# A change to a kernel

A Trainium2 kernel in raw Bass. Each change is traced through the code before it is run; then its result is given, and at the end why.

## The inputs

From the reference program:

~~~python
D_MODEL = 1024
BATCH = 1
SEQ = 512
DEPTH = 1
ATTN_HEADS = 8
HEAD_DIM = 64
ATTN_WIDTH = ATTN_HEADS * HEAD_DIM
CONV_GROUPS = 8
CONV_CH = D_MODEL - ATTN_WIDTH
MIX_WIDTH = ATTN_WIDTH + CONV_CH
IN_COLS = 3 * ATTN_WIDTH + 2 * CONV_CH
CONV_KERNEL = 31
MOBA_BLOCK = 256
MOBA_TOPK = 3
Q_CHUNK = 128
NUM_BUCKETS = 32
MAX_DISTANCE = 128
D_FF = -(-8 * D_MODEL // (3 * 256)) * 256
RMS_EPS = 1e-6
LN_EPS = 1e-5
NEG_INF = -1e30
ATTN_SCALE = HEAD_DIM ** -0.5
DEPTH_2 = 2
ROT_DIM = HEAD_DIM // 4
ROPE_THETA = 500000.0
Q_BLOCK = 128
EPS = 1e-6
FOX_HEADS = D_MODEL // (2 * HEAD_DIM)
FOX_WIDTH = FOX_HEADS * HEAD_DIM
FOX_FGATE_BIAS = 3.0
DIFF_V_DIM = 2 * HEAD_DIM
DIFF_HEADS = D_MODEL // (2 * DIFF_V_DIM)
DIFF_WIDTH = DIFF_HEADS * DIFF_V_DIM
DSA_HEADS = D_MODEL // (2 * HEAD_DIM)
DSA_NOPE = HEAD_DIM - ROT_DIM
DSA_WIDTH = DSA_HEADS * HEAD_DIM
DSA_KV_RANK = 128
IDX_HEADS = 4
IDX_DIM = 64
IDX_TOPK_MAX = 256
SB_HEADS = D_MODEL // (2 * HEAD_DIM)
D_FF_2 = 2816
def setup_inputs(seed=0):
    out = dict(first_inputs(seed))
    for name, value in second_inputs(seed + 1).items():
        if name != "x":
            out[name + "_2"] = value
    return out
def setup_inputs(seed=0):
    import zlib
    import numpy as np
    out = dict(_drawn_inputs(seed))
    spreads = {}
    factors = {'mix_norm_g': 3.44,
     'conv_ln_g': 2.782,
     'ffn_norm_g': 3.068,
     'ffn_norm_2': 2.965,
     'final_norm_2': 8.077,
     'ev_fgate_b_2': 26.624,
     'ev_subln_2': 4.281,
     'od_kv_norm_2': 8.0,
     'ffn_conv_b_2': 2.908}
    for name, (base, spread) in spreads.items():
        noise = np.random.default_rng([zlib.crc32(name.encode()), seed]).standard_normal(out[name].shape)
        drawn = base * np.exp(spread * noise) if base else spread * noise
        out[name] = __import__('jax').numpy.asarray(drawn.astype(out[name].dtype))
    for name, factor in factors.items():
        out[name] = (out[name] * factor).astype(out[name].dtype)
    return out
~~~

## The kernel

This version passes the check below. Parts that the changes do not touch are left out, as marked.

~~~python
# ... lines 1 to 4 stand in the diff
from concourse import mybir
F32 = mybir.dt.float32
F32R = mybir.dt.float32r
BF16 = mybir.dt.bfloat16
I32 = mybir.dt.int32
ALU = mybir.AluOpType
ACT = mybir.ActivationFunctionType
AX = mybir.AxisListType
P = 128
S = 512
D = 1024
DC = D // P
HD = 64
HEADS = 8
FF = 2816
FC = FF // P
# ... lines 21 to 24 left out
IDXH = 4
TOPK = min(256, S // 4)
DIFFH = 4
SCALE = HD ** -0.5
# ... lines 29 to 31 left out
LN_EPS = 1e-5
LAM_INIT = 0.8 - 0.6 * math.exp(-0.3 * 0)
MAGIC = 12582912.0
# ... lines 35 to 41 stand in the diff
    BASE[_name], PAIR[_name] = _n, _o
    _n += _k
    _o += 4 if _name.startswith("down") else _k
NSLAB = _n
# ... lines 46 to 69 left out
QKV = {"in1": 0, "in2": 6, "in3": 19}
# ... lines 71 to 100 left out
UNITS = plan_units()
AHEAD = 3
def filler_steps():
    plan, step = {}, 0
    for i in range(-AHEAD, 24):
        count = 2 if i < 21 or i == 23 else 3
        plan[i] = [(6 + (step + k) // 8, (step + k) % 8) for k in range(count)]
        step += count
# ... lines 109 to 115 stand in the diff
LATER = {26: 0, 27: 1, 28: 2, 30: 3}
def runs_of(t):
    return [UNITS[t][i:i + 16] for i in range(0, len(UNITS[t]), 16)]
SEMS = (
    "consts", "add0", "pos_in", "bias_in", "rows_out", "bias_out", "fg_out", "nc_in",
    "whi", "wlo", "slab",
    "sq", "sums", "root", "rstd", "u",
    "ahi", "alo", "x",
    "gains", "sq3", "acc", "acc2", "acc3", "afree", "r23_act", "r23_dve", "rtok_mm", "rtok", "evg", "ev",
    "lin", "fconv", "fstep", "silu", "h", "hhi", "hlo",
    "pad", "glu_g", "glu", "taps", "ln_sum", "ln_act", "ln_dve", "brow_mm", "brow_ev", "masks",
# ... lines 127 to 133 stand in the diff
)
def build(nc, weights, vectors, x_in, positions, bias_rows, buckets, uk, uv,
          squares, ramp, out):
    ctx = ExitStack()
    decay_dram = nc.dram_tensor("decay_rows_scratch", (HEADS, S), F32, kind="Internal").ap()
    rows_dram = nc.dram_tensor("bias_rows_scratch", (HEADS, 640), F32, kind="Internal").ap()
    with ctx:
        def sb(name, shape, dt=F32):
            return ctx.enter_context(nc.sbuf_tensor(name, shape, dt))
# ... lines 143 to 146 left out
        raw = sb("raw", [P, 2, 2048])
        w_hi = sb("w_hi", [P, 2, 2048], F32R)
        w_lo = sb("w_lo", [P, 2, 2048], F32R)
        tmp = sb("tmp", [P, 6, S])
# ... lines 151 to 163 left out
        def area(*wanted):
            with ExitStack() as here:
                return [here.enter_context(nc.sbuf_tensor(n, s, d)) for n, s, d in wanted]
# ... lines 167 to 177 left out
        ring3, pT3, qk3, v3, ckv, v4, wuk, wuv, iwq, score, selm, max8 = area(
            *[(n + "3", s, d) for n, s, d in common],
            ("qk3", [P, 16, S], F32), ("v3", [P, QT, 512], F32), ("ckv", [P, S], F32),
            ("v4", [P, QT, 512], F32), ("wuk", [RANK, 4, P], F32), ("wuv", [P, 512], F32), ("iwq", [P, QT, IDXH], F32),
# ... lines 182 to 184 left out
        RING = {1: ring1, 2: ring2, 3: ring3}
        PT = {1: pT1, 2: pT2, 3: pT3}
        QK = {1: qk1, 2: qk2, 3: qk3}
# ... lines 188 to 195 stand in the diff
        def lane_rows(lane):
            return slice(HD * lane, HD * lane + HD)
        def lane_ring(u, lane):
            return RING[u.t][:, (2 * u.n + lane) % 8, 0:u.w]
        def lane_scores(u, lane):
            pair = 0 if shared(u) else u.n % 2
            return ps[:, 2 * pair + lane, 0:u.w]
# ... lines 203 to 211 left out
        sem = {name: ctx.enter_context(nc.semaphore("s_" + name)) for name in SEMS}
        landed = [ctx.enter_context(nc.semaphore(f"s_landed{j}")) for j in range(2)]
# ... lines 214 to 219 left out
        def _(sp):
            sp.dma_start(vec[:, :], vectors).then_inc(sem["consts"], 16)
            sp.dma_start(sq_f[:, :, :], squares[:, :, :]).then_inc(sem["consts"], 16)
            for c in range(0, DC, 2):
                sp.dma_start(xT[:, c, :], x_in[c]).then_inc(s_x[c], 16)
            for n in range(2):
                sp.dma_start(raw[:, n, :], weights[n]).then_inc(landed[n], 16)
            with sp.Fori(0, NSLAB // 2 - 1) as i:
# ... lines 228 to 233 stand in the diff
            sp.wait_ge(s_out, 16 * DC)
        @block.gpsimd
        def _(pool):
            def wait(name, value):
                pool.wait_ge(sem[name], value)
# ... lines 239 to 249 left out
            def add_squares(k):
                for c in range(1, DC):
                    wait("sq", DC * NORM[k] + c + 1)
# ... lines 253 to 257 left out
            for c in range(1, 6):
                for squares_in, first, total, name in (("sq", 0, 3, "acc2"), ("sq3", 2, 5, "acc3")):
# ... lines 260 to 263 left out
                    nc.gpsimd.tensor_tensor(tmp[:, total, :], tmp[:, first if c == 1 else total, :],
                                            tmp[:, first + step * (c % 2), :], ALU.add).then_inc(sem[name], 1)
# ... lines 266 to 268 left out
            for h in range(HEADS):
                row = bass.AP(tensor=decay_dram.tensor, offset=h * S, ap=[[0, P], [1, S]])
                pool.dma_start(ncb[:, h, :], row).then_inc(sem["nc_in"], 16)
            wait("nc_in", 16 * HEADS)
            wait("cq_ev", 1)
            for u in runs_of(2)[1]:
# ... lines 275 to 283 left out
                nc.gpsimd.tensor_tensor(own, own, tri_b.unsqueeze(1).to_broadcast([P, 2, P]), ALU.add
                                        ).then_inc(sem["dec"], 1)
            add_squares(4)
            add_squares(5)
# ... lines 288 to 294 stand in the diff
        @block.tensor
        def _(pe):
            def wait(name, value):
                pe.wait_ge(sem[name], value)
            def slab_waits(n, o):
                wait("wlo", n + 1)
# ... lines 301 to 327 left out
            def project(name, j, fill=None, halves=(0, 1), tokens=False):
                n, o = BASE[name] + j, PAIR[name] + j
                slab_waits(n, o)
                bank = 2 * (o % 2)
                if tokens:
                    last = token_major(n % 2, bank)
                else:
                    last = feature_major(n % 2, bank, a_hi, a_lo, 0, DC, True, True, fill, halves)
                last.then_inc(sem["slab"], 1)
# ... lines 337 to 363 left out
                    last.then_inc(sem["slab"], 1)
# ... lines 365 to 379 left out
                        pe.wait_ge(sem["wlo"], i * 2 + (n + 1))
                        pe.wait_ge(sem[free], i * 2 + (value + j))
                        feature_major(n % 2, 2 * (o % 2), a_hi, a_lo, 0, DC, True, True
                                      ).then_inc(sem["slab"], 1)
# ... lines 384 to 387 left out
            def ffn_down(name, f, k):
                for p in range(4):
                    k0 = 0
                    for t, nk in enumerate(DOWN_K):
                        n = BASE[name] + 3 * p + t
                        o = PAIR[name] + p
                        wait("wlo", n + 1)
                        if t == 0:
                            wait(*BANK_FREE[o - 2])
                        fill = (lambda c: wait("hlo", FC * f + c + 1)) if p == 0 else None
                        feature_major(n % 2, 2 * (o % 2), h_hi, h_lo, k0, nk, t == 0, t == 2,
                                      fill).then_inc(sem["slab"], 1)
# ... lines 400 to 406 left out
            def scores(u):
# ... lines 408 to 410 left out
                elif u.n >= 2:
                    wait("taken", 2 * (u.n - 1))
                if u.kind == "diff" and u.first:
                    wait("rope", 5 + u.p)
                if u.kind == "fox" and u.first and u.p % 2 == 0:
                    wait("qkv", QKV["in2"] + (9 if u.p == 0 else 12))
                if u.t == 2 and u.n == ALONE:
                    wait("qkv", QKV["in2"] + 13)
# ... lines 419 to 429 stand in the diff
                        qq, kk = qk3[f, 4 + u.p, q], qk3[f, KEYS[u.p], 0:u.w]
                    else:
                        c = 8 if u.kind in ("diff", "sb") else 0
                        qq, kk = QK[u.t][f, c + u.p, q], QK[u.t][f, c + 4 + u.p, 0:u.w]
                    m = pe.matmul(lane_scores(u, lane), qq, kk, start=True, stop=u.kind != "sb")
                    if u.kind != "sb":
                        m.then_inc(sem["sc"], 1)
                if u.kind == "sb":
                    for lane in range(2):
                        pe.matmul(lane_scores(u, lane)[:, u.w - P:u.w], ident_b[:, :], causal[:, 385:513],
                                  start=False, stop=True).then_inc(sem["sc"], 1)
# ... lines 441 to 452 left out
            def values(u):
# ... lines 454 to 456 left out
                if u.t == 2 and u.first and u.p % 2 == 0:
                    j = {"diff": (6, 7), "fox": (10, 13)}[u.kind][u.p // 2]
                    wait("qkv", QKV["in2"] + j)
# ... lines 460 to 462 left out
                if u.kind == "sb" and u.m == 0:
                    wait("dv", 5)
                    wait("k_ev", 4)
# ... lines 466 to 480 left out
            def expand_values(t):
                if t == 0:
                    pe.wait_ge(sem["l3_in"], 32)
                    wait("kv_dve", 2)
                    wait("lg_relu", 12)
                if t >= 2:
                    wait("v_ev", t - 1)
                pe.matmul(ps[:, 6 + t % 2, :], ckv[:, t * P:(t + 1) * P], wuv[:, :], start=True, stop=True
                          ).then_inc(sem["v_mm"], 1)
            def expand_keys(p):
                if p < 2:
                    wait("v_ev", p + 3)
                else:
                    wait("k_ev", p - 1)
                pe.matmul(ps[:, 6 + p % 2, :], wuk[:, p, :], ckv[:, :], start=True, stop=True
                          ).then_inc(sem["k_mm"], 1)
            def filler(name, j, step):
# ... lines 498 to 504 stand in the diff
                    t, dst = step // 2, ps[:, 2 + step // 4, (step // 2 % 2) * 256:(step // 2 % 2) * 256 + 256]
                    for k in range(step % 2 * 4, step % 2 * 4 + 4):
                        c = k * 256
# ... lines 508 to 511 left out
                if step == 7:
                    last.then_inc(sem["slab"], 1)
            def attend(run, steps={}):
                n, kind = len(run), run[0].kind
                for i in range(-AHEAD, n + 4):
                    if i + AHEAD < n:
                        scores(run[i + AHEAD])
                    for j, step in steps.get(i, ()):
                        filler(f"in{run[0].t}", j, step)
                    if 0 <= i < n:
                        turn(run[i])
                    if 1 <= i <= n:
                        values(run[i - 1])
                    if 0 <= i - 3 < n and run[i - 3].last and run[i - 3].kind == "diff":
                        h = run[i - 3].p
                        wait("df_sq", h + 1)
                        if i < n and run[i].kind != "diff":
                            wait("pt", 2 * run[i].n + 2)
                        if h:
                            wait("df_ln", h)
                        pe.matmul(ps[:, BT + 1, :], ones, tmp[:, 0, :], start=True, stop=True
                                  ).then_inc(sem["df_sum"], 1)
# ... lines 534 to 588 left out
            def latent():
                wait("kv_sq", 1)
                wait("rtok", 2)
                pe.matmul(ps[:, 6, :], ones, tmp[:, 2, :], start=True, stop=True).then_inc(sem["kv_sum"], 1)
            def index_logits(b):
                for h in range(IDXH):
                    g = (QT - 1 - b) * IDXH + h
                    if g >= IDXH:
                        wait("lg_relu", g - IDXH + 1)
                    elif h == IDXH - 1:
                        wait("kv_root", 1)
                    f = slice(HD * (h % 2), HD * (h % 2) + HD)
                    pe.matmul(ps[:, LOGIT_BANK[h], 0:P * (b + 1)], qk3[f, 2 + h // 2, b * P:(b + 1) * P],
                              qk3[f, 1, 0:P * (b + 1)], start=True, stop=True).then_inc(sem["lg_mm"], 1)
            project("in3", 0, in_fill("norm5"))
            late_sum(5)
            project("in3", 1)
            wait("rstd", ROOT[5])
            token_rows(tmp[:, 5, :])
            wait("qkv", QKV["in3"] + 1)
# ... lines 609 to 634 stand in the diff
            out_proj("out3", "att3")
            ffn_up("up3", "norm6", 6)
            ffn_down("down3", 2, 7)
        @block.scalar
        def _(act):
            A = nc.scalar
            def wait(name, value):
                act.wait_ge(sem[name], value)
            def split(n):
                if n >= NSLAB:
                    return
                act.wait_ge(landed[n % 2], 16 * (n // 2 + 1))
                if n >= 2:
                    wait("slab", n - 1)
                A.copy(w_hi[:, n % 2, :], raw[:, n % 2, :]).then_inc(sem["whi"], 1)
            def squares_of(k, c):
# ... lines 651 to 660 left out
                A.activation(tmp[:, c % 2, :], xT[:, c, :], ACT.Square).then_inc(sem["sq"], 1)
# ... lines 662 to 707 left out
                A.activation(tmp[:, c % 2, :], xT[:, c, :], ACT.Square).then_inc(sem["sq"], 1)
# ... lines 709 to 739 left out
                        act.wait_ge(sem["slab"], i * 2 + (n + 1))
# ... lines 741 to 746 left out
            def ffn_conv(name, f):
                cols = COL["ffn2" if f == 1 else "ffn3"]
                with act.Fori(0, FC // 2) as i:
                    act.preload_act_table_set("silu_and_others")
                    for j in range(2):
                        n, before = BASE[name] + j, FC * (f - 1) + j
                        act.wait_ge(sem["slab"], i * 2 + (n + 1))
                        act.wait_ge(landed[n % 2], i * 16 + 16 * ((n + 2) // 2 + 1))
                        A.copy(w_hi[:, n % 2, :], raw[:, n % 2, :]).then_inc(sem["whi"], 1)
                        for g in (1, 0):
                            if g:
                                act.wait_ge(sem["evg"], i * 2 + (FC * f + j + 1))
                                act.wait_ge(sem["hlo"], i * 2 + (FC * f + j - 1))
                            else:
                                act.wait_ge(sem["ev"], i * 2 + (FC * f + j + 1))
                                act.wait_ge(sem["h"], i * 2 + (FC * f + j))
# ... lines 763 to 768 left out
                        act.wait_ge(sem["h"], i * 2 + (FC * f + j + 1))
                        A.copy(h_hi[:, i * 2 + j, :], tmp[:, 3 + j, :]).then_inc(sem["hhi"], 1)
            def exps(u):
                for lane in range(2):
                    slot = (2 * u.n + lane) % 8
                    wait("taken", 2 * u.n + lane + 1)
                    e = lane_ring(u, lane)
                    A.activation(e, e, ACT.Exp, bias=stat[:, slot, 0:1], scale=-1.0,
                                 accum_out=stat[:, slot, 1:2]).then_inc(sem["ex"], 1)
            def sticks(u):
                if u.n >= 4:
                    wait("tr", 2 * (u.n - 4) + 2)
                for lane in range(2):
                    wait("sc", 2 * u.n + lane + 1)
                    A.activation(lane_ring(u, lane), lane_scores(u, lane), ACT.Sigmoid, scale=-1.0
                                 ).then_inc(sem["taken"], 1)
            def move(u):
                if u.n >= 2:
                    wait("pv", u.n - 1)
                if u.kind == "sb" and u.m == 0:
                    wait("dv", 5)
                for lane in lanes_of(u):
                    diff = u.kind == "diff"
# ... lines 792 to 802 stand in the diff
                                      ).then_inc(sem["rot_odd" if pair % 2 else "rot_even"], 16)
            def out_chunk(u):
                return (4 if u.kind in ("diff", "sb") else 0) + u.p
            def attend(run, filled={}, spare=lambda i: None):
                n, kind = len(run), run[0].kind
                ends = {i: u for i, u in enumerate(run) if u.last}
                for i in range(-AHEAD, n + 6):
# ... lines 810 to 829 left out
                    if u is not None:
                        if u.kind == "fox" and u.p == 0:
                            wait("slab", BASE["in2"] + 13)
# ... lines 833 to 865 left out
            for j in range(10):
# ... lines 867 to 876 left out
                if j >= 4:
                    wait("slab", n + 1)
                    bank = ps[:, 2 * (o % 2):2 * (o % 2) + 2, :]
                    if j < 8:
                        A.activation(qk1[:, 2 * (j - 4):2 * (j - 4) + 2, :], bank, ACT.Copy,
                                     scale=SCALE if j < 6 else 1.0).then_inc(sem["qkv"], 1)
                    else:
                        A.copy(v1[:, :, 256 * (j - 8):256 * (j - 7)], bank.rearrange(
                            "p b (t c) -> p (b t) c", c=256)).then_inc(sem["qkv"], 1)
            act.preload_act_table_set("natural_log_exp_and_others")
            attend(runs_of(1)[0], spare=lambda i: split(BASE["out1"] + 1) if i == -1 else None)
            for c in range(4):
                wait("ln_dve", c + 1)
                A.activation(tmp[:, c, :], cacc[:, c, :], ACT.Square).then_inc(sem["ln_act"], 1)
# ... lines 891 to 907 left out
            for j in range(6):
                split(BASE["in2"] + j + 2)
                if j == 0:
# ... lines 911 to 915 left out
                    A.activation(fg[:, 1, :], fg[:, 1, :], ACT.Ln, bias=vec[0:HEADS, COL["one"]:COL["one"] + 1]
                                 ).then_inc(sem["fg_act"], 1)
                    wait("partners", 1)
# ... lines 919 to 956 stand in the diff
                        elif h == IDXH - 1:
# ... lines 958 to 967 stand in the diff
            out_phase("down3", 7)
            root(7)
        @block.vector
        def _(dve):
            Vv = nc.vector
            def wait(name, value):
                dve.wait_ge(sem[name], value)
            def split(n):
                if n >= NSLAB:
                    return
                wait("whi", n + 1)
                Vv.tensor_tensor(w_lo[:, n % 2, :], raw[:, n % 2, :], w_hi[:, n % 2, :].bitcast(F32),
                                 ALU.subtract).then_inc(sem["wlo"], 1)
# ... lines 981 to 984 left out
            def normed(k, name):
                split(0)
                wait("rstd", ROOT[k])
                for c in range(DC + 1):
                    if c < DC:
                        if c >= 2:
                            wait("alo", LOWS[name] + c - 1)
                        Vv.scalar_tensor_tensor(out=tmp[:, 2 + c % 2, :], in0=xT[:, c, :],
                                                scalar=col("gain", DC * k + c), in1=tmp[:, 5, :],
                                                op0=ALU.mult, op1=ALU.mult).then_inc(sem["u"], 1)
# ... lines 995 to 1002 left out
            def out_phase(name):
                per = 3 if name.startswith("down") else 1
                for p in range(4):
                    for t in range(per):
                        n = BASE[name] + per * p + t
                        if t == per - 1:
                            wait("slab", n + 1)
                            bank = 2 * ((PAIR[name] + p) % 2)
# ... lines 1011 to 1063 left out
                        dve.wait_ge(sem["slab"], i * 2 + (n + 1))
# ... lines 1065 to 1067 left out
                                         ALU.subtract).then_inc(sem["wlo"], 1)
# ... lines 1069 to 1080 left out
            def ffn_conv(name, f):
                cols = COL["ffn2" if f == 1 else "ffn3"]
                with dve.Fori(0, FC // 2) as i:
                    for j in range(2):
                        n, o = BASE[name] + j, PAIR[name] + j
                        before = FC * (f - 1) + j
                        dve.wait_ge(sem["slab"], i * 2 + (n + 1))
# ... lines 1088 to 1092 left out
                                         ALU.subtract).then_inc(sem["wlo"], 1)
                        for tap in (1, 0):
                            for g in (1, 0):
# ... lines 1096 to 1101 left out
                                to = tmp[:, 3 + j if g else 2, lag:S]
# ... lines 1103 to 1112 left out
            for lo, hi, n in ((0, 1, 5), (0, 2, 11), (0, 3, 11), (0, 4, 4 * TAPS - 27)):
                for _ in range(n):
                    done = [sum(c == d for d, _ in tap_order) for c in range(4)]
# ... lines 1116 to 1118 left out
            def taps(count):
                for _ in range(count):
# ... lines 1121 to 1125 left out
                    if j == 0:
                        wait("glu", c + 1)
                        Vv.tensor_scalar(cacc[:, c, :], src, col("conv_w", c * TAPS), col("conv_b", c),
                                         ALU.mult, ALU.add).then_inc(sem["taps"], 1)
# ... lines 1130 to 1136 left out
            def move_features(name, j, dst, scale, halves=2, pair=None):
                n, o = BASE[name] + j, PAIR[name] + j
                wait("slab", n + 1)
                bank = 2 * (o % 2 if pair is None else pair)
                rows = (r23[:, :] if name == "in2" else tmp[:, 5, :]).unsqueeze(1).to_broadcast([P, halves, S])
                Vv.scalar_tensor_tensor(out=dst, in0=ps[:, bank:bank + halves, :], scalar=scale, in1=rows,
                                        op0=ALU.mult, op1=ALU.mult).then_inc(sem["qkv"], 1)
            def move_tokens(name, j, v, c0, pair=None):
                n, o = BASE[name] + j, PAIR[name] + j
                wait("slab", n + 1)
                bank = 2 * (o % 2 if pair is None else pair)
# ... lines 1148 to 1157 stand in the diff
                wait("rope_t", r + 1)
                wait("rope_c", r + 1)
                Vv.tensor_tensor(x, x, sc, ALU.add).then_inc(sem["rope"], 1)
            def taken(u):
                if u.n >= 4:
                    wait("tr", 2 * (u.n - 4) + 2)
                if u.kind == "diff" and u.m == 3:
                    wait("rope", 8)
                for lane in range(2):
                    h = 2 * u.p + lane
                    slot = (2 * u.n + lane) % 8
                    dst, src = lane_ring(u, lane), lane_scores(u, lane)
                    wait("sc", 2 * u.n + lane + 1)
# ... lines 1171 to 1180 left out
                    Vv.tensor_tensor_reduce(out=dst, in0=src, in1=mask, scale=-1.0, scalar=3e38, op0=ALU.add,
                                            op1=ALU.min, accum_out=stat[:, slot, 0:1]).then_inc(sem["taken"], 1)
            def sb_left(u):
                for lane in range(2):
                    wait("taken", 2 * u.n + lane + 1)
                    back = lane_ring(u, lane)[:, ::-1]
                    Vv.tensor_tensor_scan(back, back, back, 1.0, ALU.mult, ALU.bypass).then_inc(sem["pr"], 1)
# ... lines 1188 to 1210 left out
            def attend(run, spare=lambda i: None, filled={}):
                n, kind = len(run), run[0].kind
                ends = {i: u for i, u in enumerate(run) if u.last}
                name = f"att{run[0].t}"
                for i in range(-AHEAD, n + 6):
                    a = i + AHEAD
                    if a < n and run[a].kind != "sb":
                        if run[a] is runs_of(3)[1][0]:
                            latent_masks()
                        taken(run[a])
                    if 0 <= a - 1 < n:
                        if run[a - 1].kind == "sb":
                            sb_left(run[a - 1])
                        else:
                            factors(run[a - 1])
                    spare(i)
                    if i - 1 in filled:
                        split(BASE["in2"] + filled[i - 1] + 2)
                    if i in filled:
                        filled_slab(filled[i])
                    u = evicted(run, i)
                    if u is not None:
                        fills[name] += 1
                        c = (4 if u.kind == "sb" else 0) + u.p
                        wait("ahi", FILL[name] + fills[name])
                        Vv.tensor_tensor(a_lo[:, c, :], ps[:, BO + u.group % 2, :],
                                         a_hi[:, c, :].bitcast(F32), ALU.subtract).then_inc(sem["oev"], 1)
                    if i - 5 in ends and ends[i - 5].kind == "diff":
                        u = ends[i - 5]
                        wait("df_root", u.p + 1)
                        Vv.scalar_tensor_tensor(out=qk2[:, 8 + u.p, :], in0=ps[:, BO + u.group % 2, :],
                                                scalar=small[:, 6:7], in1=tmp[:, 0, :], op0=ALU.mult,
                                                op1=ALU.mult).then_inc(sem["oev"], 1)
                    if filled and i in LATER:
                        u = ends[4 * LATER[i] + 3]
                        fills[name] += 1
                        low(4 + u.p, qk2[:, 8 + u.p, :], FILL[name] + fills[name])
# ... lines 1248 to 1338 left out
            Vv.memset(ring2[:, 6:8, :], 0.0).then_inc(sem["partners"], 1)
            for j in range(6):
                n, o = BASE["in2"] + j, PAIR["in2"] + j
                if j == 0:
                    wait("slab", n + 1)
                    wait("r23_dve", 2)
                    Vv.tensor_tensor(fg[:, 0, :], ps[0:HEADS, 2 * (o % 2), :], r23[0:HEADS, :], ALU.mult
                                     ).then_inc(sem["qkv"], 1)
                    wait("qkv", QKV["in2"] + 1)
# ... lines 1348 to 1356 left out
                for c in range(2 * j - 2, 2 * j) if 1 <= j < 5 else ():
                    Vv.scalar_tensor_tensor(out=xT[:, c, :], in0=xT[:, c, :], scalar=col("gain", DC * 2 + c),
                                            in1=tmp[:, 0, :], op0=ALU.mult, op1=ALU.mult).then_inc(sem["x"], 1)
# ... lines 1360 to 1362 left out
                if j == 1:
# ... lines 1364 to 1366 left out
                    Vv.tensor_tensor_scan(fg[:, 1, :], fg[:, 2, :], fg[:, 2, :], 0.0, ALU.add, ALU.bypass
                                          ).then_inc(sem["fg_dve"], 1)
                    wait("fg_dve", 3)
# ... lines 1370 to 1382 stand in the diff
            wait("rstd", ROOT[5])
            Vv.memset(ring3[:, 0:4, :], 0.0).then_inc(sem["partners"], 1)
            rounds = sorted((r + (0, 3, 6)[2 - b], 2 - b, b, r) for b in range(3) for r in range(TOPK // 8))
            rounds = [(b, r) for _, _, b, r in rounds]
            done_top, last_of = [0], {}
            def top_rounds(count):
                def replace(k):
                    b, r = rounds[k]
                    wait("top8", k + 1)
                    Vv.match_replace(score[:, b, 0:P * (b + 2)], max8[:, b, :], score[:, b, 0:P * (b + 2)],
                                     TAKEN).then_inc(sem["topr"], 1)
                    last_of[b] = k + 1
                first, end = done_top[0], min(done_top[0] + count, len(rounds))
                for k in range(first, end):
                    b, r = rounds[k]
                    same = k > first and rounds[k - 1][0] == b
                    if same:
                        replace(k - 1)
                    if b in last_of:
                        wait("topr", last_of[b])
                    Vv.max(max8[:, b, :], score[:, b, 0:P * (b + 2)]).then_inc(sem["top8"], 1)
                    if k > first and not same:
                        replace(k - 1)
                if end > first:
                    replace(end - 1)
                done_top[0] = end
            def index_scores():
                wait("iw_tr", 1)
                Vv.tensor_scalar(iwq[:, :, :], ps[:, 7, :].rearrange("p (t f) -> p t f", f=P)[:, :, 32:36],
                                 IDXH ** -0.5, None, ALU.mult).then_inc(sem["iw_ev"], 1)
# ... lines 1413 to 1415 left out
            def add_heads(b):
                for h in range(IDXH):
                    g = (QT - 1 - b) * IDXH + h
                    wait("lg_relu", g + 1)
                    wait("score", 3 + g)
                    dst = score[:, b - 1, 0:P * (b + 1)]
                    Vv.scalar_tensor_tensor(out=dst, in0=tmp[:, LOGIT_TILE[h], 0:P * (b + 1)],
                                            scalar=iwq[:, b, h:h + 1], in1=dst, op0=ALU.mult,
                                            op1=ALU.add).then_inc(sem["score"], 1)
# ... lines 1425 to 1491 stand in the diff
                    split(BASE["out3"] + 1)
                if 0 <= i < 16:
                    top_rounds(2 if i in (2, 3) else 1)
            def latent_masks():
                top_rounds(len(rounds))
# ... lines 1497 to 1499 left out
                for b in range(3):
                    Vv.tensor_scalar(selm[:, b + 1, 0:P * (b + 2)], score[:, b, 0:P * (b + 2)], TAKEN / 2, NEG,
                                     ALU.is_gt, ALU.mult).then_inc(sem["selm"], 1)
# ... lines 1503 to 1515 left out
    return np.stack([np.ones((P, P)), np.eye(P)], axis=1).astype(np.float32)
# ... lines 1517 to 1524 left out
def pack_weights(w_in, w_out, w_gate, w_up, w_down, ev_in, ev_out, od_in, od_out, ffn_in, ffn_out):
    r = lambda a, n: np.arange(a, a + n)
    none = lambda n: np.full(n, -1)
# ... lines 1528 to 1539 left out
    both = np.concatenate([w_gate, w_up], axis=1)
    halves = [np.concatenate([r(P * j, P), r(FF + P * j, P)]) for j in range(FC)]
    res += slabs(both, halves)
# ... lines 1543 to 1545 left out
                 + [r(256 * j, 256) for j in (0, 2, 4, 1, 3, 5)])
    res += slabs(ev_out, every)
    res += slabs(ffn_in[0], halves)
# ... lines 1549 to 1556 stand in the diff
    return np.stack(res).reshape(len(res), P, 2048)
def pack_vectors(gains, conv_w, conv_b, ln_g, ln_b, ffn_w, ffn_b, subln, kv_norm, fgate_b, lams):
    v = np.zeros((P, NCOL), np.float32)
    def put(name, a):
        v[:a.shape[0], COL[name]:COL[name] + a.shape[1]] = a
    put("gain", np.concatenate([g.reshape(DC, P).T for g in gains], axis=1))
    put("conv_w", conv_w.T.reshape(4, P, TAPS).transpose(1, 0, 2).reshape(P, 4 * TAPS))
    for name, a in (("conv_b", conv_b), ("ln_g", ln_g), ("ln_b", ln_b)):
        put(name, a.reshape(4, P).T)
    for layer, name in enumerate(("ffn2", "ffn3")):
        both = np.concatenate([ffn_w[layer], ffn_b[layer][None]], axis=0)
        put(name, both.reshape(4, 2, FC, P).transpose(3, 2, 1, 0).reshape(P, FC * 8))
    put("subln", subln.reshape(P, 1))
    put("kv_norm", kv_norm.reshape(P, 1))
    put("fgate_b", fgate_b.reshape(HEADS, 1))
    put("lam", np.stack(lams, axis=1))
# ... lines 1573 to 1579 stand in the diff
    return v
def kernel(**inputs):
    import concourse.bacc as bacc
    from concourse.bass_utils import run_bass_kernel_spmd
    a = {k: np.asarray(v) for k, v in inputs.items()}
    nc = bacc.Bacc("TRN2", target_bir_lowering=False, num_devices=1)
    bias_rows = np.concatenate([a["rel_bias"], np.full((1, HEADS), NEG, np.float32)], axis=0)
# ... lines 1587 to 1615 left out
~~~

## The check

Each version is built for the chip and then run in the instruction-level simulator with its race detector on. The run must end, and the outputs must be finite and agree with the reference within bounds. A version can fail by a data race, a semaphore race, a deadlock, NaN or inf, wrong values, a read of memory that it has not written, or a refusal by the build. The simulator fills memory that was never written with NaN and refuses most reads of bytes that still belong to an earlier tile.

## Change 1, to the kernel above

~~~diff
--- before.py
+++ after.py
@@ -1,4 +1,5 @@
 from contextlib import ExitStack
+import itertools
 import math
 import numpy as np
 import concourse.bass as bass
@@ -35,7 +36,7 @@
 TWO_PI = (6.28125, 0.0019350051879882812, 3.019915981956753e-07)
 PHASES = [("in1", 10), ("out1", 4), ("up1", FC), ("down1", 12),
           ("in2", 13), ("out2", 4), ("up2", FC), ("down2", 12),
-          ("in3", 11), ("out3", 4), ("up3", FC), ("down3", 12)]
+          ("in3", 10), ("out3", 4), ("up3", FC), ("down3", 12)]
 BASE, PAIR = {}, {}
 _n = _o = 0
 for _name, _k in PHASES:
@@ -109,7 +110,7 @@
     return plan
 STEPS = filler_steps()
 FILLED = {i: steps[-1][0] for i, steps in STEPS.items() if steps[-1][1] == 7}
-STEPS3 = {-3: [(10, 0), (10, 1), (10, 2)], -2: [(10, 3), (10, 4), (10, 5)], -1: [(10, 6), (10, 7)]}
+STEPS3 = {-3: [(9, 0), (9, 1), (9, 2)], -2: [(9, 3), (9, 4), (9, 5)], -1: [(9, 6), (9, 7)]}
 TOKENS = (5, 6, 9, 12)
 ALONE = 16 + 24 + AHEAD
 ALONE3 = 53
@@ -127,7 +128,7 @@
     "rope_dve", "rope_act",
     "qkv", "partners", "rot_even", "rot_odd", "rope_t", "rope_c", "rope", "fg_ev", "fg_act", "fg_dve", "cq_mm", "cq_ev", "age", "dec",
     "lam_dve", "lam_mm", "lam_act",
-    "l3_in", "kv_sq", "kv_sum", "kv_root", "kv_dve", "v_mm", "v_ev", "k_mm", "k_ev", "iw_tr", "iw_ev",
+    "l3_in", "ik_in", "kr_in", "kv_sq", "kv_sum", "kv_root", "kv_dve", "v_mm", "v_ev", "k_mm", "k_ev", "iw_tr", "iw_ev",
     "lg_mm", "lg_relu", "score", "top8", "topr", "selm",
     "sc", "taken", "ex", "rc", "pr", "tr", "pt", "pv", "v_shift", "dv",
     "df_e2", "df_sq", "df_sum", "df_ln", "df_root", "oev",
@@ -188,8 +189,9 @@
         V = {1: v1, 2: v2, 3: v3}
         ps = ctx.enter_context(nc.psum_tensor("ps", [P, 8, 512], F32))
         BX, BT, BO = 3, 4, 6
-        PARTNER = {(t, pair): 6 if (t, pair) == (2, 3) else 2 * (pair % 2)
-                   for t, first in ((2, 0), (3, 4)) for pair in range(first, first + 4)}
+        ROPES = [(2, 8 + 2 * pair, 2) for pair in range(4)] + [(3, 0, 1), (3, 2, 2), (3, 4, 2), (3, 6, 2)]
+        ROPED = list(itertools.accumulate(count for _, _, count in ROPES))
+        PARTNER = [6 if pair == 3 else 2 * (pair % 2) for pair in range(len(ROPES))]
         v_plain, v_steps = pT3, (cosT, sinT, wuv)
         KEYS = (1, 2, 3, 0)
         LOGIT_BANK, LOGIT_TILE = (7, 4, 5, 6), (0, 1, 2, 4)
@@ -228,6 +230,9 @@
                 for j in range(2):
                     sp.wait_ge(sem["wlo"], i * 2 + (j + 1))
                     sp.dma_start(raw[:, j, :], weights[i * 2 + (j + 2)]).then_inc(landed[j], 16)
+            if NSLAB % 2:
+                sp.wait_ge(sem["wlo"], NSLAB - 2)
+                sp.dma_start(raw[:, 0, :], weights[NSLAB - 1]).then_inc(landed[0], 16)
             for c in range(DC):
                 sp.wait_ge(sem["x"], DC * UPDATE["norm7"] + c + 1)
                 sp.dma_start(out[c], xT[:, c, :]).then_inc(s_out, 16)
@@ -288,7 +293,7 @@
             wait("slab", BASE["in3"])
             pool.dma_start(wuk[:, :, :], uk).then_inc(sem["l3_in"], 16)
             pool.dma_start(wuv[:, :], uv).then_inc(sem["l3_in"], 16)
-            wait("qkv", QKV["in3"] + 9)
+            wait("qkv", QKV["in3"] + 8)
             pool.dma_start(v3[1:P, :, :], v_plain[0:P - 1, :, :]).then_inc(sem["v_shift"], 16)
             pool.dma_start(v3[0:1, 1:QT, :], v_plain[P - 1:P, 0:QT - 1, :]).then_inc(sem["v_shift"], 16)
             add_squares(6)
@@ -419,11 +424,11 @@
                 if u.t == 1 and u.n < 2:
                     wait("qkv", 5 + u.n)
                 if u.kind == "sb" and u.m == 0:
+                    wait("qkv", QKV["in3"] + 9)
+                if u.n == ALONE3:
                     wait("qkv", QKV["in3"] + 10)
-                if u.n == ALONE3:
-                    wait("qkv", QKV["in3"] + 11)
                 if u.kind == "dsa" and u.m == 0:
-                    wait("rope", 16)
+                    wait("rope", ROPED[7])
                 for lane in range(2):
                     f = lane_rows(lane)
                     if u.kind == "dsa":
@@ -498,7 +503,7 @@
                 n = BASE[name] + j
                 if step == 0:
                     wait("wlo", n + 1)
-                    wait("qkv", QKV[name] + (j if name == "in2" else j - 1))
+                    wait("qkv", QKV[name] + j)
                 if name == "in3" or j not in TOKENS:
                     last = feature_major(n % 2, 2, a_hi, a_lo, step, 1, step == 0, step == DC - 1, at=step)
                 else:
@@ -609,26 +614,26 @@
             for t in range(QT):
                 m = pe.transpose(ps[:, 7, t * P:(t + 1) * P], qk3[:, 0, t * P:(t + 1) * P], ident)
             m.then_inc(sem["iw_tr"], 1)
-            project("in3", 2, halves=(0,))
+            project("in3", 2)
+            latent()
+            wait("rope", ROPED[5])
+            wait("ik_in", 32)
+            index_logits(3)
             project("in3", 3)
-            latent()
-            wait("rope", 12)
             wait("iw_ev", 1)
-            index_logits(3)
+            index_logits(2)
             project("in3", 4)
-            index_logits(2)
+            index_logits(1)
             project("in3", 5)
-            index_logits(1)
-            project("in3", 6)
             expand_values(0)
             expand_values(1)
-            project("in3", 7, tokens=True)
+            project("in3", 6, tokens=True)
             expand_values(2)
             expand_values(3)
-            project("in3", 8, tokens=True)
+            project("in3", 7, tokens=True)
             expand_keys(0)
             expand_keys(1)
-            project("in3", 9)
+            project("in3", 8)
             expand_keys(2)
             expand_keys(3)
             attend(UNITS[3], STEPS3)
@@ -792,11 +797,12 @@
                     wait("tr", 2 * u.n + (2 if diff else lane + 1))
                     A.copy(PT[u.t][:, (2 * u.n + lane) % 4, 0:u.w], ps[:, BT + lane, 0:u.w]
                            ).then_inc(sem["pt"], 2 if diff else 1)
-            def partners(t, pair, chunk):
+            def partners(pair):
+                t, chunk, count = ROPES[pair]
                 if pair >= 2:
-                    wait("rope", 2 * pair - 2)
-                rows, slot = QK[t][:, chunk:chunk + 2, :], PARTNER[t, pair]
-                to = RING[t][:, slot:slot + 2, :]
+                    wait("rope", ROPED[pair - 2])
+                rows, slot = QK[t][:, chunk:chunk + count, :], PARTNER[pair]
+                to = RING[t][:, slot:slot + count, :]
                 for base in (0, HD):
                     for a, b in ((0, 8), (8, 0)):
                         act.dma_start(to[base + a:base + a + 8, :, :], rows[base + b:base + b + 8, :, :]
@@ -919,38 +925,35 @@
                 if j >= 1:
                     if j < 5:
                         wait("qkv", QKV["in2"] + j + 1)
-                        partners(2, j - 1, 8 + 2 * (j - 1))
+                        partners(j - 1)
             attend(UNITS[2], FILLED)
             late_phase("out2", 4)
             ffn_conv("up2", 1)
             late_down("down2", 5)
             root(5)
-            for j in range(11):
-                if j < 10:
-                    split(BASE["in3"] + j + 2)
+            for j in range(9):
+                split(BASE["in3"] + j + 2)
                 if j == 0:
                     wait("partners", 2)
-                if j < 2:
-                    wait("qkv", QKV["in3"] + j + 1)
-                    partners(3, 4 + j, 2 * j)
-                if j in (4, 5):
-                    wait("qkv", QKV["in3"] + j)
-                    partners(3, 2 + j, 2 * j - 4)
-                if j == 9:
-                    act.preload_act_table_set("sigmoid_and_others")
+                    wait("qkv", QKV["in3"] + 1)
+                    partners(4)
+                    A.activation(tmp[:, 2, :], ckv[:, :], ACT.Square).then_inc(sem["kv_sq"], 1)
+                if j == 1:
+                    wait("qkv", QKV["in3"] + 2)
+                    partners(5)
+                    wait("rope", ROPED[4])
+                    for to in (0, HD):
+                        act.dma_start(qk3[to:to + HD, 1, :], qk3[HD:P, 0, :]).then_inc(sem["ik_in"], 16)
                 if j == 2:
-                    wait("qkv", QKV["in3"] + 3)
-                    A.activation(tmp[:, 2, :], ckv[:, :], ACT.Square).then_inc(sem["kv_sq"], 1)
-                if j == 3:
                     wait("kv_sum", 1)
                     A.activation(tmp[:, 4, :], ps[:, 6, :], ACT.Ln, bias=col("eps"), scale=1.0 / RANK
                                  ).then_inc(sem["kv_root"], 1)
                     wait("kv_root", 1)
                     A.activation(tmp[:, 3, :], tmp[:, 4, :], ACT.Exp, scale=-0.5).then_inc(sem["kv_root"], 1)
-                if 3 <= j < 6:
-                    b = 6 - j
+                if 2 <= j < 5:
+                    b = 5 - j
                     for h in range(IDXH):
-                        g = IDXH * (j - 3) + h
+                        g = IDXH * (j - 2) + h
                         wait("lg_mm", g + 1)
                         if g >= IDXH:
                             wait("score", 3 + g - IDXH + 1)
@@ -958,10 +961,18 @@
                             wait("kv_root", 2)
                         A.activation(tmp[:, LOGIT_TILE[h], 0:P * (b + 1)], ps[:, LOGIT_BANK[h], 0:P * (b + 1)],
                                      ACT.Relu).then_inc(sem["lg_relu"], 1)
-                if j in (6, 7):
-                    for t in (2 * j - 12, 2 * j - 11):
+                if j == 3:
+                    wait("kv_dve", 1)
+                    act.dma_start(qk3[HD:HD + 16, 0, :], qk3[0:16, 0, :]).then_inc(sem["kr_in"], 16)
+                if j in (3, 4):
+                    wait("qkv", QKV["in3"] + j)
+                    partners(3 + j)
+                if j in (5, 6):
+                    for t in (2 * j - 10, 2 * j - 9):
                         wait("v_mm", t + 1)
                         A.copy(v4[:, t, :], ps[:, 6 + t % 2, :]).then_inc(sem["v_ev"], 1)
+                if j == 8:
+                    act.preload_act_table_set("sigmoid_and_others")
             attend(UNITS[3], spare=lambda i: split(BASE["out3"] + 1) if i == 0 else None)
             late_phase("out3", 6)
             ffn_conv("up3", 2)
@@ -1148,10 +1159,11 @@
                 Vv.tensor_tensor(v[:, :, c0:c0 + 256], ps[:, bank:bank + 2, :].rearrange(
                     "p b (t c) -> p (b t) c", c=256), small[:, 8:12].unsqueeze(2).to_broadcast([P, QT, 256]),
                     ALU.mult).then_inc(sem["qkv"], 1)
-            def rope(t, r, chunk):
-                x = QK[t][:, chunk, :]
-                sc = RING[t][:, PARTNER[t, r // 2] + r % 2, :]
-                pair = r // 2
+            def rope(r):
+                pair = next(i for i, done in enumerate(ROPED) if r < done)
+                t, chunk, count = ROPES[pair]
+                k = r - (ROPED[pair] - count)
+                x, sc = QK[t][:, chunk + k, :], RING[t][:, PARTNER[pair] + k, :]
                 wait("rot_odd" if pair % 2 else "rot_even", 64 * (pair // 2 + 1))
                 Vv.tensor_tensor(sc, sc, sinT[:, :], ALU.mult).then_inc(sem["rope_t"], 1)
                 Vv.tensor_tensor(x, x, cosT[:, :], ALU.mult).then_inc(sem["rope_c"], 1)
@@ -1370,13 +1382,13 @@
                     Vv.tensor_scalar(fg[:, 2, :], fg[:, 1, :], -1.0, None, ALU.mult).then_inc(sem["fg_dve"], 1)
                 if 2 <= j < 6:
                     for r in (2 * (j - 2), 2 * (j - 2) + 1) if j < 5 else ():
-                        rope(2, r, 8 + r)
+                        rope(r)
                 if j == 5:
                     wait("cq_mm", 1)
                     Vv.tensor_copy(cq_t[:, :, :], ps[:, 7, 0:QT * 8].rearrange("p (t h) -> p t h", h=HEADS)
                                    ).then_inc(sem["cq_ev"], 1)
                     wait("cq_ev", 1)
-            attend(UNITS[2], lambda i: rope(2, 8 + i, 16 + i) if i in (-2, -1) else None, FILLED)
+            attend(UNITS[2], lambda i: rope(8 + i) if i in (-2, -1) else None, FILLED)
             late_phase("out2", "norm4", 4)
             ffn_conv("up2", 1)
             late_down("down2", "norm5", 5)
@@ -1425,67 +1437,66 @@
             def value_steps():
                 wait("v_shift", 32)
                 wait("v_mm", 4)
-                wait("rope", 16)
+                wait("rope", ROPED[7])
                 for b in range(QT - 1):
                     Vv.tensor_tensor(v_steps[b][:, :], v3[:, b, :], v_plain[:, b, :], ALU.subtract
                                      ).then_inc(sem["dv"], 1)
                 wait("dv", QT)
                 Vv.tensor_tensor(v3[0:P - 1, :, :], v3[0:P - 1, :, :], v_plain[0:P - 1, :, :], ALU.subtract
                                  ).then_inc(sem["dv"], 1)
-            for j in range(11):
-                if j == 10:
-                    break
+            for j in range(9):
                 if j == 0:
-                    move_features("in3", 0, qk3[:, 0:2, :], 1.0)
+                    wait("slab", BASE["in3"] + 1)
+                    bank = 2 * (PAIR["in3"] % 2)
+                    Vv.scalar_tensor_tensor(out=qk3[:, 0, :], in0=ps[:, bank, :], scalar=1.0, in1=tmp[:, 5, :],
+                                            op0=ALU.mult, op1=ALU.mult)
+                    Vv.scalar_tensor_tensor(out=ckv[:, :], in0=ps[:, bank + 1, :], scalar=1.0, in1=tmp[:, 5, :],
+                                            op0=ALU.mult, op1=ALU.mult).then_inc(sem["qkv"], 1)
                 elif j == 1:
                     move_features("in3", 1, qk3[:, 2:4, :], 1.0)
-                elif j == 2:
-                    move_features("in3", 2, ckv[:, :].unsqueeze(1), 1.0, halves=1)
-                elif j < 7:
-                    move_features("in3", j, qk3[:, 2 * (j - 3) + 4:2 * (j - 3) + 6, :], SCALE)
-                elif j < 9:
+                elif j < 6:
+                    move_features("in3", j, qk3[:, 2 * (j - 2) + 4:2 * (j - 2) + 6, :], SCALE)
+                elif j < 8:
                     wait("rtok", 2)
-                    move_tokens("in3", j, v_plain, 256 * (j - 7))
+                    move_tokens("in3", j, v_plain, 256 * (j - 6))
                 else:
-                    move_features("in3", j, qk3[:, 2 * (j - 9) + 12:2 * (j - 9) + 14, :], 1.0)
-                if j < 10:
-                    split(BASE["in3"] + j + 2)
+                    move_features("in3", j, qk3[:, 12:14, :], 1.0)
+                split(BASE["in3"] + j + 2)
                 if j == 1:
-                    Vv.memset(v3[0:1, 0, :], 0.0).then_inc(sem["dv"], 1)
                     token_roots(2)
+                    wait("iw_tr", 1)
+                    for r in (8, 9, 10):
+                        rope(r)
                     index_scores()
-                    rope(3, 8, 0)
-                    wait("rope", 9)
+                if j == 2:
+                    wait("ik_in", 32)
                     Vv.tensor_scalar(qk3[:, 0, :], qk3[:, 0, :], col("rope_rows"), None, ALU.mult
                                      ).then_inc(sem["kv_dve"], 1)
-                    rope(3, 9, 1)
-                if j == 2:
-                    rope(3, 10, 2)
-                    rope(3, 11, 3)
-                if j == 3:
                     wait("kv_root", 2)
                     Vv.scalar_tensor_tensor(out=ckv[:, :], in0=ckv[:, :], scalar=col("kv_norm"),
                                             in1=tmp[:, 3, :], op0=ALU.mult, op1=ALU.mult
                                             ).then_inc(sem["kv_dve"], 1)
-                if 3 <= j < 6:
+                if 2 <= j < 5:
                     wait("iw_ev", 1)
-                    add_heads(6 - j)
+                    add_heads(5 - j)
+                if j == 5:
+                    Vv.memset(v3[0:1, 0, :], 0.0).then_inc(sem["dv"], 1)
+                    rope(11)
+                    rope(12)
                 if j == 6:
-                    rope(3, 12, 4)
-                    rope(3, 13, 5)
-                if j == 7:
-                    rope(3, 14, 6)
-                    rope(3, 15, 7)
-                if 4 <= j < 10:
-                    top_rounds(6 if j < 9 else 3)
-                if j in (8, 9):
-                    for p in (2 * j - 16, 2 * j - 15):
+                    rope(13)
+                    rope(14)
+                if 3 <= j < 9:
+                    top_rounds(6 if j < 8 else 3)
+                if j in (7, 8):
+                    wait("kr_in", 16)
+                    for p in (2 * j - 14, 2 * j - 13):
                         wait("k_mm", p + 1)
                         Vv.tensor_tensor(qk3[:, KEYS[p], :], ps[:, 6 + p % 2, :], qk3[:, 0, :], ALU.add
                                          ).then_inc(sem["k_ev"], 1)
             def between(i):
                 if i == 0:
-                    move_features("in3", 10, qk3[:, 14:16, :], 1.0, pair=1)
+                    move_features("in3", 9, qk3[:, 14:16, :], 1.0, pair=1)
                 if i == -1:
                     value_steps()
                 if i == 1:
@@ -1549,8 +1560,8 @@
     down(ffn_out[0])
     ckv, ckr, ciq, ciw, cik, sq = 512, 640, 656, 912, 916, 980
     res += slabs(od_in, [
-        np.concatenate([r(ckr, 16), none(16), r(ciw, 4), none(28), r(ckr, 16), none(48), r(cik, 64), r(cik, 64)]),
-        r(ciq, 256), r(ckv, 128), r(0, 256), r(256, 256)] + [r(sq + 256 * j, 256) for j in (0, 1, 4, 5, 2, 3)])
+        np.concatenate([r(ckr, 16), none(16), r(ciw, 4), none(28), r(cik, 64), r(ckv, 128)]),
+        r(ciq, 256), r(0, 256), r(256, 256)] + [r(sq + 256 * j, 256) for j in (0, 1, 4, 5, 2, 3)])
     res += slabs(od_out, every)
     res += slabs(ffn_in[1], halves)
     down(ffn_out[1])
@@ -1573,7 +1584,7 @@
     row = np.arange(P) % HD
     inv = (np.float32(500000.0) ** (-np.arange(0, 16, 2, dtype=np.float32) / np.float32(16))).astype(np.float32)
     put("freq", np.where(row < 16, inv[row % 8], 0).astype(np.float32)[:, None])
-    put("rope_rows", (row < 16).astype(np.float32)[:, None])
+    put("rope_rows", (np.arange(P) < 16).astype(np.float32)[:, None])
     put("rot_sign", np.where(row < 8, -1, 1).astype(np.float32)[:, None])
     for name, value in (("half_pi", math.pi / 2), ("eps", EPS), ("ln_eps", LN_EPS), ("one", 1.0)):
         v[:, COL[name]] = value
~~~

### Trace

1. Hunks in order.
- Imports: `itertools`.
- PHASES: `in3` 11 to 10 slabs. This shifts BASE/PAIR of out3, up3 and down3, and NSLAB.
- STEPS3: filler slab 10 to 9.
- SEMS: adds `ik_in`, `kr_in`.
- PARTNER becomes a list beside ROPES and ROPED; ring3 slots 0 to 3.
- sp: tail load of `raw[:, 0, :]`, `landed[0]`.
- pool: v_shift after `QKV["in3"] + 8`.
- scores: qkv and rope thresholds.
- filler: qkv threshold `+ j`.
- PE in3 body: new order of projections, latent and index_logits; PSUM banks 4 to 7; waits on `rope`, `ik_in`, `iw_ev`.
- ACT: partners(pair), in3 loop, DMAs into qk3 chunks 1 and 0.
- DVE: rope(r), its in2 callers, in3 loop, between.
- Host: slab layout and `rope_rows`.

2. NSLAB. in1 group 48, in2 group 51, in3 group 10+4+22+12 = 48, so 147. BASE: in3 99, out3 109, up3 113, down3 135. `sp.Fori(0, 72)` loads slabs 2 to 145. The tail waits `wlo` ≥ 145, meaning slab 144 (the last user of raw[0]) has been split, then loads 146. `landed[0]` totals 1+72+1 = 74 increments, and split(146) asks 16*(73+1). Closed by that equality.

3. Parity in the Fori loops. up3 starts at n = 113 and o = 97, both odd; `n % 2` and `o % 2` are fixed per j and a trip advances both by 2. The landed wait at i=0, j=0 is 16*((115)//2+1) = 16*58 on landed[1]; slab 115 is the 58th load of that buffer. Closed.

4. Slab contents. Chunk 0 is 16+16+4+28+64 = 128 columns and chunk 1 is ckv's 128, so slab 0 is 256 wide. Then iq, two q slabs, and six sb slabs: total 10. DVE j=2..5 fills qk3 chunks 4-5, 6-7, 8-9, 10-11; j=6,7 are tokens on PE and DVE alike; j=8 fills 12:14; filler 9 fills 14:16. The order (0,1,4,5,2,3) gives q, v, k. Closed.

5. Filler banks. Slab 9 goes to banks 2 and 3. Slab 8 has o = 91, also banks 2 and 3, and its move is qkv QKV+9, exactly the filler's `QKV[name] + j`. Slab 7 (o = 90) held banks 0 and 1; the sb scores wait QKV+9, above its +8. ALONE3 waits QKV+10, the count after `between(0)`. Closed.

6. Rope tables. Counts 2,2,2,2,1,2,2,2 give ROPED = 2,4,6,8,9,11,13,15. The in2 callers issue r = 0..5, then `rope(8 + i)` gives 6 and 7, chunks 14 and 15 in slots 6 and 7. The in3 callers issue 8,9,10 then 11 to 14, total 15 = ROPED[7]. Partner slots: pair 4 slot 0, pair 5 slots 2-3, pair 6 slots 0-1 after rope 9, pair 7 slots 2-3 after rope 11. Each partners call adds 64; pair 4 waits rot_even 192, pair 5 rot_odd 192, pairs 6 and 7 wait 256. No later pair can add to its count before the earlier wait has passed, because `wait("rope", ROPED[pair - 2])` stands in front. Closed.

7. Chunk 0 and chunk 1. The PE transposes qk3 chunk 0 before DVE ropes it: `wait("iw_tr", 1)` closes that. ACT copies rows 64:128 of chunk 0 into both halves of chunk 1 after rope 9. DVE masks chunk 0 only after `ik_in` 32, so the DMA reads are done and rope 9 is done through ACT's wait. Row 0:16 is then copied to 64:80 after `kv_dve` 1, and k_ev waits `kr_in` 16. The chunk-1 reader index_logits waits `ik_in` 32, the full count of two DMAs. Closed.

8. First vector op of DVE j=0 carries no increment; the second carries qkv. Does qkv cover qk3 chunk 0? The Trainium skill's ScalarE/VectorE queue is strict FIFO, and its relaxed-order warning concerns a read by the same engine with no semaphore between. The reader here waits on the later op's completion. How the race detector counts this is not decided by the printed lines, so some doubt remains.

9. Progress. ACT j=1 waits qkv +2 (DVE j=1 move), issues partners(5), waits rope 9; DVE's rope(8) needs only partners(4), issued at ACT j=0. DVE rope(9) needs partners(5), already issued. ACT j=2 needs kv_sum from latent, whose waits are `kv_sq` 1 (ACT j=0) and `rtok` 2 (DVE token_roots). ACT j=3 waits kv_dve 1, made at DVE j=2 before add_heads(3). No cycle seen.

10. PSUM bank 7 on the PE. It receives `pe.transpose(ps[:, 7, t * P:(t + 1) * P], ...)` with `iw_tr`. The DVE reads it in index_scores: `Vv.tensor_scalar(iwq[:, :, :], ps[:, 7, :].rearrange(...)...)` with `iw_ev`. The next PE writer of bank 7 is index_logits(3): h=0 has g = 0, LOGIT_BANK[0] = 7, width P*4 = 512, the entire bank.
The previous code had `wait("iw_ev", 1)` before index_logits(3). The new order is project 2, latent, `wait("rope", ROPED[5])`, `wait("ik_in", 32)`, index_logits(3), project 3, and only then `wait("iw_ev", 1)`.

11. Does another wait cover the read? Inside index_logits, g=0 has neither the `g >= IDXH` wait nor the `kv_root` one (h = 3 only).
- rope ≥ 11 is reached by the third call of `for r in (8, 9, 10): rope(r)`; `index_scores()` comes after that loop on DVE, so rope 11 precedes the bank-7 read.
- `ik_in` 32 comes from ACT DMAs gated by rope 9, also before index_scores.
- latent's `rtok` 2 comes from token_roots, before the ropes; `kv_sq` is from ACT j=0.
- project 2's bank is that of slab 0, freed by qkv +1; its wlo 102 is DVE's split(101) at j=0.
None of these follows `iw_ev`. DVE becomes free for index_scores at the very moment the PE is released to write bank 7. The Trainium skill's PSUM page states that a TensorE write and a VectorE read of one bank and quadrant must be kept apart by a semaphore. Here the bytes also overlap: columns t*128+32..35 of bank 7 lie in 0:512. The access is unordered, and the overwrite could also spoil iwq.

12. Remaining logits. Bank 6 (h=3) waits kv_root 1, the Ln that reads latent's sum. index_logits(2) waits lg_relu 1 for bank 7. The waits in add_heads start at score 3; lines after index_scores that feed it are left out. expand_values banks 6/7 wait lg_relu 12. Those hold.

13. Weighing. The slab tail, the rope counts and the ik copy hold. The certain fault is the bank-7 write of index_logits(3), which lost its `iw_ev` wait; it is missing on every schedule, so a race detector should report it before output values are compared. The doubt of step 8 would be the same class. Forecast: a data race on PSUM bank 7 between the PE logits and the DVE read of the transposed index weights.

Verdict before the run: it fails with a data race (chance of passing: 4 in 100).

### Result

The version failed with a data race.

~~~text
PsumBankConflict: PSUM bank conflict (core 0): PE WRITE(ps) and the earlier DVE READ(ps) both use PSUM bank 7, partitions 0-31, and nothing orders them: the earlier instruction is DVE instruction #1035 and engine PE is only synchronized with DVE instructions through #1034.
Prior Instruction I-10148 : DVE TensorScalarPtr wait:S[s_iw_tr]>=1 out=[dt.float32@iwq_set:[[16, 128], [1, 16]]] in=[dt.float32@ps_set+3616:[[4096, 128], [128, 4], [1, 4]], 0.5] op0=AluOpType.mult reverse0=False op1=AluOpType.bypass reverse1=False apply_transpose=False is_tensor_scalar_addr=False is_scalar_tensor_tensor=False is_tensor_tensor_scan=False negate_second_output=False  update:S[s_iw_ev]++1
Current Instruction I-4758 :  PE Matmult wait:S[s_ik_in]>=32 out=[dt.float32@ps_set+3584:[[4096, 128], [1, 512]]] in=[dt.float32@qk3_set+512:[[8192, 64], [1, 512]], dt.float32@qk3_set+1408:[[8192, 64], [1, 128]]] start_tensor_calc=True stop_tensor_calc=True tile_size=(64, 128) tile_position=(0, 0)  update:S[s_lg_mm]++1
~~~

## Trying a fix

Steps 10 and 11 found it. DVE #1035 (I-10148) reads bank 7 and increments `iw_ev`; PE I-4758, the h=0 matmul of `index_logits(3)`, is synchronized only through #1034. The `iw_ev` wait must stand before that first writer; the later one then becomes redundant.

~~~diff
--- before.py
+++ after.py
@@ -619,7 +619,7 @@
             wait("rope", ROPED[5])
             wait("ik_in", 32)
+            wait("iw_ev", 1)
             index_logits(3)
             project("in3", 3)
-            wait("iw_ev", 1)
             index_logits(2)
             project("in3", 4)
~~~

The PE now reaches bank 7 only after `index_scores` has read it. No cycle arises: that read needs `iw_tr`, already issued, and ropes 8 to 10, which the PE already awaits through `ROPED[5]`. No count changes. The remaining risk is a second fault that the stop hid, mainly in the bank parity after the shorter `in3`, where `out3` now starts at pair 93 and some waits are left out. Chance of passing: 80 in 100.

The patched version passed the check.

The run confirms that waiting for `iw_ev` before `index_logits(3)` orders the pair, and the check found no second fault behind it, in the bank parity that the forecast feared or elsewhere; the patched version was not run on a chip. The patch cures the fault. It gives up only the overlap of the first logits matmuls and `project("in3", 3)` with the bank-7 read, and no part of the change.

## Why change 1 failed

The deciding rule is the one that step 11 takes from the Trainium skill's PSUM page: a TensorE write and a VectorE read of one bank and quadrant need a semaphore between them. Before the change, `wait("iw_ev", 1)` stood in front of `index_logits(3)`.

A chip would be harmed when the two meet. The page gives `PSUM_COLLISION`, status 1004 and wrong read data, and an earlier overwrite would put logits into `iwq`. Chip: not run.

The trace in hindsight. Steps 10 and 11 decided it, and they hold. The recount agrees on 147 slabs, 74 increments of `landed[0]`, ROPED ending in 15, and columns t*128+32 to 35.

Step 8 left a doubt about the first DVE op without an increment. The patched version keeps those lines, so the checker accepts them; that settles nothing for the chip. Steps 9 and 11 place `rtok` 2 in `token_roots`, whose body is left out, and step 11's wait on project 2's bank also rests partly on left-out lines of `slab_waits`.

To carry over. When a change reorders PE work or moves a wait, take the first writer of each reused PSUM bank and check that the waits in front of it are met only after every earlier read or write of that bank's quadrants by another engine. A wait on an increment that the other engine makes just before its access does not cover that access.
